# Two-layer modulated latent/context backbone with FFN, gMLP and attention

A Trainium2 kernel in Tile, and a series of changes to it. Each change is traced through the code, then its result is given.

Each sublayer multiplies normalized, modulated activations by streamed weights, in PSUM banks, then adds a gated result to the residual `z` and normalizes it in `End`. Operands are split into a high and a low `F32R` half; `split_later` writes the high half at once and queues the low half until `flush`, and `products` issues three matmuls per operand pair. `Acts` keeps some activations on chip and spills the rest to DRAM, `feed` reads them back into `q` tiles, and `prepare` splits them into `acts` boxes. Between matmuls `fill` advances the modulation vectors and runs functions delayed by `later`. The framework derives the waits that the data needs from the order in which accesses are written, and pinned engines keep that order.

## The inputs

The reference program's inputs, by name, type and shape:

~~~text
x: float32 [1, 512, 1024]
c: float32 [1, 1024]
ctx: float32 [1, 256, 1024]
c_ctx: float32 [1024]
w_mod: float32 [2, 1024, 9216]
b_mod: float32 [2, 9216]
ln_g: float32 [2, 3, 1024]
ln_b: float32 [2, 3, 1024]
ffn_w_in: float32 [2, 2, 1024, 5632]
ffn_w_out: float32 [2, 2, 2816, 1024]
gmlp_w_in: float32 [1, 1024, 6144]
gmlp_ln_g: float32 [1, 3072]
gmlp_ln_b: float32 [1, 3072]
gmlp_w_s: float32 [1, 8, 128, 128]
gmlp_b_s: float32 [1, 8, 128]
gmlp_w_out: float32 [1, 3072, 1024]
attn_w_qkv: float32 [1, 1024, 1536]
attn_q_norm: float32 [1, 128]
attn_k_norm: float32 [1, 128]
attn_w_o: float32 [1, 1024, 1024]
~~~

## The kernel

This version passes the check below. Parts that the changes do not touch are left out, as marked.

~~~python
from contextlib import ExitStack, contextmanager, nullcontext
import concourse.bass as bass
import concourse.tile as tile
from concourse import bass_isa, mybir
from concourse.masks import make_identity
F32 = mybir.dt.float32
F32R = mybir.dt.float32r
AF = mybir.ActivationFunctionType
ALU = mybir.AluOpType
AX = mybir.AxisListType
P = 128
D = 1024
KD = D // P
LAT = 512
CTX = 256
NB_LAT = LAT // P
NB_CTX = CTX // P
NB = NB_LAT + NB_CTX
TOK = LAT + CTX
DEPTH = 2
N_MOD = 9
D_FF = 2816
GMLP_HALF = 3072
GMLP_CH = GMLP_HALF // P
GMLP_GROUPS = 8
HEAD_DIM = 128
N_HEADS = 8
N_KV = 2
GRID_W = 64
ALPHA = (2.0 * DEPTH) ** 0.25
LN_EPS = 1e-5
Z_EPS = LN_EPS / ALPHA**2
RMS_EPS = 1e-6
FF = D_FF // P
W_BUFS = 8
RAW_BUFS = 6
MRAW_BUFS = 3
ZRAW_BUFS = 3
READ_LATER, TURN_LATER = 4, 7
FIRST_OPEN = [(2, 0), (3, 0), (4, 0)]
SECOND_OPEN = [(2, 1), (0, 0), (3, 1), (1, 0), (4, 1), (0, 1), (5, 0), (1, 1), (5, 1)]
OPEN = [(0, 0), (1, 0), (0, 1), (2, 0), (1, 1), (3, 0), (2, 1), (4, 0), (3, 1), (5, 0), (4, 1), (5, 1)]
OPENED = 6
KEPT, READ_BACK = 4, 10
KEPT_LAT, READ_BACK_LAT = 12, 9
AHEAD = 3
CLOSE, CLOSE_LAT = 6, 4
HALF = 3
HT = HALF * P
MOD_PLAN = [
    [(0, 2), (0, 3), (0, 4)],
    [(0, 5), (0, 6), (0, 7), (0, 8), (1, 0), (1, 1)],
    [(1, 5), (1, 2), (1, 3)],
# ... lines 54 to 58 left out
    def __init__(self, tc, engine):
        self.tc, self.engine = tc, engine
    def __getattr__(self, name):
        f = getattr(self.engine, name)
        def call(*args, **kwargs):
            return self.tc.keep_in_program_order(f(*args, **kwargs))
        return call
class Backbone:
# ... lines 67 to 71 left out
    def run(self):
        tc = self.tc
        with (
            tc.tile_pool(name="const", bufs=1) as self.const,
            tc.tile_pool(name="main", bufs=1) as self.main,
            tc.tile_pool(name="small", bufs=2) as self.small,
            tc.tile_pool(name="dram", bufs=1, space=bass.MemoryType.DRAM) as self.dram,
        ):
            with ExitStack() as self.psum_stack:
                self.psum_layout(0)
                self.body()
    def psum_layout(self, pairs):
        self.psum_stack.close()
        pool = self.tc.tile_pool(name=f"psum{pairs}", bufs=8 - 2 * pairs, space=bass.MemoryType.PSUM)
        self.psum, self.pairs = self.psum_stack.enter_context(pool), pairs
    def bank(self):
        return self.psum.tile([P, 512], F32, tag="ps", name="ps")
    def pair(self):
        return self.psum.tile([P, 1024], F32, tag="pp", bufs=self.pairs, name="pp")
    def box(self, name, dt=F32R):
        return self.main.tile([P, 3072], dt, tag="box", bufs=9, name=name)
    def q(self, *shape):
        return self.main.tile([P, *shape], F32, tag="q", bufs=6, name="q")
    def sm(self, shape, name, bufs=4, dt=F32):
        if shape == [P]:
            name, bufs = "s512", 3
        return self.small.tile([P, *shape], dt, tag=name, name=name, bufs=bufs)
    def mm(self, out, lhsT, rhs, start, stop, **kw):
        self.pe.matmul(out, lhsT, rhs, start=start, stop=stop, **kw)
    def tp(self, out, in_):
        n = in_.shape[0]
        self.pe.transpose(out, in_, self.ident[0:n, 0:n])
    def split(self, hi, lo, src):
        i = self.act.copy(hi, src)
        self.dve.tensor_tensor(lo, src, hi.bitcast(F32), ALU.subtract)
        return i.ins
    def split_later(self, hi, lo, src, key=None):
        self.act.copy(hi, src)
        self.lows.append((key, lambda: self.dve.tensor_tensor(lo, src, hi.bitcast(F32), ALU.subtract)))
    def flush(self):
        lows, self.lows = self.lows, []
        for _, f in lows:
            f()
    def slot(self, post, n=1, fills=0):
        self.flush()
        self.pump(n)
        if self.combining is not None:
            if next(self.combining, self) is self:
                self.combining = None
        else:
            self.fill(fills)
        post()
    def rstd(self, var, n, mul=None, eps=LN_EPS):
        ve = self.sm([n], f"ve{n}")
        rs = self.sm([n], f"rs{n}", 8 if n == 4 else 4)
        if mul is None:
            self.dve.tensor_scalar(ve, var, eps, None, ALU.add)
        else:
            self.dve.tensor_scalar(ve, var, mul, eps, ALU.mult, ALU.add)
        self.last_rstd = self.nc.gpsimd.tensor_tensor(rs, ve, self.mhalf[:, 0:1].to_broadcast([P, n]), ALU.pow).ins
        return rs
    def weight_order(self):
        io = self.io
        jobs = []
        def ffn(l, s, strassen=True, kernel_start=False):
            wi = io["ffn_w_in"][l, s].rearrange("(k p) f -> p k f", p=P)
            wo = io["ffn_w_out"][l, s]
            def cut(o, f, half):
                return wi[:, 4 * half : 4 * half + 4, o + f * P : o + f * P + P]
            start = FIRST_OPEN + SECOND_OPEN if kernel_start else OPEN
# ... lines 142 to 155 left out
        def piece(wo, f, half):
            return wo[f * P : f * P + P, half * 512 : half * 512 + 512]
        def out(wo, order, n):
            for x in range(0, len(order), n):
                jobs.append(("u", [piece(wo, f, half) for half in range(2) for f in order[x : x + n]]))
        def through(wo, n):
            for half, order in enumerate(Acts.orders(n, KEPT, READ_BACK)):
                jobs.append(("u", [piece(wo, f, half) for f in order]))
# ... lines 164 to 191 left out
    def load_raw(self):
        while self.raw_live < RAW_BUFS and self.wsrc:
            src = self.wsrc.pop(0)
            raw = self.main.tile([P, 512], F32, tag="raw", bufs=RAW_BUFS, name="raw")
# ... lines 196 to 199 left out
    def take(self):
        self.load_raw()
        return self.wraw.pop(0)
    def drop(self, n):
        self.raw_live -= n
        self.load_raw()
    def sums(self):
        return self.main.tile([P, 512], F32, tag="sums", bufs=2, name="sums")
    def unit_of(self, src):
        w = self.main.tile([P, 2, 512], F32R, tag="w", bufs=W_BUFS, name="w")
# ... lines 210 to 213 left out
    def units(self, jobs):
        dve = self.dve
        for kind, srcs in jobs:
# ... lines 217 to 244 left out
            yield w
    def pump(self, most=9):
        while self.wlive + self.reserve < W_BUFS and most:
            w = next(self.unit, None)
            if w is None:
                return
            self.wready.append(w)
            self.wlive += 1
            most -= 1
    def weights(self, n):
        while len(self.wready) < n:
            assert self.wlive + self.reserve < W_BUFS
            self.pump(1)
        out, self.wready = self.wready[:n], self.wready[n:]
        if any(key is w for key, _ in self.lows for w in out):
            self.flush()
        return out
    def release(self, n):
        self.wlive -= n
    def filler_raw(self):
        while len(self.mraw) < MRAW_BUFS and self.mseq:
            raw = self.main.tile([P, 512], F32, tag="mraw", bufs=MRAW_BUFS, name="mraw")
            self.sp.dma_start(raw, self.mseq.pop(0))
            self.mraw.append(raw)
    def next_raw(self):
        self.filler_raw()
        return self.mraw.pop(0)
    def zplace(self):
        return self.main.tile([P, 512], F32, tag="zraw", bufs=ZRAW_BUFS, name="zraw")
    def acc(self):
        return self.main.tile([P, 512], F32, tag="acc", bufs=4, name="acc")
    def mod_unit(self, l, i):
        nc, io = self.nc, self.io
        nconds = self.nconds(l, i)
        m = self.mods[l, i] = self.dram.tile([2, D], F32, name=f"mod{l}{i}")
        for c in range(nconds):
            nc.gpsimd.dma_start(m[c : c + 1, :], io["b_mod"][l, i * D : i * D + D].unsqueeze(0))
        for half in range(2):
            accs = [self.acc() for _ in range(nconds)]
            for k in range(KD):
                raw, dve = self.next_raw(), self.dve
                for c in range(nconds):
                    cs = self.cs[:, c * KD + k : c * KD + k + 1]
                    if k:
                        dve.scalar_tensor_tensor(accs[c], raw, cs, accs[c], ALU.mult, ALU.add)
                    else:
                        dve.tensor_scalar(accs[c], raw, cs, None, ALU.mult)
                self.filler_raw()
                if k < KD - 1:
                    yield
            s = slice(half * 512, half * 512 + 512)
            for c in range(nconds):
                nc.gpsimd.partition_all_reduce(accs[c], accs[c], P, bass_isa.ReduceOp.add)
                nc.gpsimd.dma_start(m[c : c + 1, s], accs[c][0:1, :], accum_op=ALU.add)
            yield
        self.mod_sent.add((l, i))
        if i % 3 == 2:
            self.mod_done.add((l, i))
        elif {(l, i - i % 3), (l, i - i % 3 + 1)} <= self.mod_sent:
            self.later(READ_LATER, lambda: self.mod_columns(l, i - i % 3))
    def nconds(self, l, i):
        return 2 if (l, i) < (1, 5) else 1
    def mod_columns(self, l, i):
        n = self.nconds(l, i)
        srcs = [self.mods[l, x][c : c + 1, :] for c in range(n) for x in (i, i + 1)]
        view = self.modT[l][:, 0:n, i * KD : (i + 2) * KD]
        f = self.columns(view, [s.rearrange("o d -> (o d)") for s in srcs])
        assert TURN_LATER > READ_LATER
        def finish():
            f()
            self.mod_done.update({(l, i), (l, i + 1)})
        self.later(TURN_LATER - READ_LATER, finish)
    def later(self, n, f):
        self.pending.append([n, f])
    def residual(self, prev, nblocks):
        for b in range(nblocks):
            self.sp.dma_start(self.z[b], self.zsrc[b])
        if prev is None:
            return
        for half in range(2):
            s = slice(half * 512, half * 512 + 512)
            rows = []
            for name in ("ln_g", "ln_b"):
                row = self.zplace()
                src = self.io[name][prev[0], prev[1], s].unsqueeze(0)
                self.sp.dma_start(row, src.to_broadcast([P, 512]))
                rows.append(row)
            for _ in range(2 if half else 4):
                yield
            for b in range(nblocks):
                z = self.z[b][:, s]
                self.dve.tensor_tensor(z, z, rows[0], ALU.mult)
                self.dve.tensor_tensor(z, z, rows[1], ALU.add)
                yield
    def residual_begin(self, prev, nblocks):
        self.zsum = [self.dram.tile([P, D], F32, name=f"zsum{b}") for b in range(nblocks)]
        self.z_begun = {(b, half) for b in range(nblocks) for half in range(2)}
        bias = self.io["ln_b"][prev[0], prev[1]].unsqueeze(0).to_broadcast([P, D])
        for b in range(nblocks):
            self.nc.gpsimd.dma_start(self.zsum[b], bias)
        self.zgain = [self.acc(), self.acc()]
        for half, gain in enumerate(self.zgain):
            src = self.io["ln_g"][prev[0], prev[1], half * 512 : half * 512 + 512]
            self.sp.dma_start(gain, src.unsqueeze(0).to_broadcast([P, 512]))
        self.zseq = [(b, half) for half in range(2) for b in range(nblocks)]
        self.zraw = []
        self.z_raw()
    def z_raw(self):
        while len(self.zraw) < ZRAW_BUFS - 1 and self.zseq:
            b, half = self.zseq.pop(0)
            raw = self.zplace()
# ... lines 356 to 368 left out
    def begin_sublayer(self, n):
# ... lines 370 to 378 left out
        self.filler = (s for u in mods for s in u)
    def fill(self, n=1):
        for _ in range(n):
            with self.behind():
                for x in self.pending:
                    x[0] -= 1
                due = [x for x in self.pending if x[0] < 0]
                self.pending = [x for x in self.pending if x[0] >= 0]
                for _, f in due:
                    f()
                next(self.filler, None)
# ... lines 390 to 396 left out
    def need(self, *units):
        for u in units:
            while u not in self.mod_done:
                self.fill()
    def load_gate(self, l, i, nblocks):
        self.need((l, i))
        gate = self.main.tile([P, 2, D], F32, tag="gate", bufs=1, name="gate")
        for c in range(2 if nblocks > NB_LAT else 1):
            self.sp.dma_start(gate[:, c], self.mods[l, i][c : c + 1, :].to_broadcast([P, D]))
        self.gate = gate
    def mod_vectors(self, l, i, nconds, prev):
        dve = self.dve
        A = self.sm([2, KD], "modA", 2)
        B = self.sm([2, KD], "modB", 2)
        shift = self.modT[l][:, 0:nconds, i * KD : (i + 1) * KD]
        scale = self.modT[l][:, 0:nconds, (i + 1) * KD : (i + 2) * KD]
        a, b = A[:, 0:nconds], B[:, 0:nconds]
        dve.tensor_scalar(a, scale, 1.0, None, ALU.add)
        r = prev * KD
        bT = self.lnT[:, 1, r : r + KD].unsqueeze(1).to_broadcast([P, nconds, KD])
        gT = self.lnT[:, 0, r : r + KD].unsqueeze(1).to_broadcast([P, nconds, KD])
        dve.tensor_tensor(b, a, bT, ALU.mult)
        dve.tensor_tensor(b, b, shift, ALU.add)
        dve.tensor_tensor(a, a, gT, ALU.mult)
        self.A, self.B = A, B
# ... lines 422 to 433 left out
    def new_comb(self, name):
        self.comb[name] = self.box("comb")[:, :].rearrange("p (x k t) -> p x k t", x=2, k=4)
# ... lines 436 to 441 left out
    def hk(self, x, k):
        return self.h[x][k // 4][:, k % 4]
# ... lines 444 to 479 left out
    def combine(self):
# ... lines 481 to 490 left out
        for n in range(HALF):
# ... lines 492 to 506 left out
            t4.append(cut(self.main.tile([P, 512], F32, tag="mraw", bufs=MRAW_BUFS, name="t4")))
# ... lines 508 to 544 left out
        for n in range(HALF):
            low("B22", n, h2[n])
    def norm_stats(self, st):
        mv = self.sm([2], "mv")
        self.dve.bn_aggr(mv, st)
        return mv, self.rstd(mv[:, 1:2], 1, eps=Z_EPS)
    def norm_bias(self, mv, rs):
        nb = self.sm([1], "nb")
        self.dve.scalar_tensor_tensor(nb, mv[:, 0:1], -1.0, rs, ALU.mult, ALU.mult)
        return nb
    def products(self, ps, b, acts, ws, first=True, last=True):
        n = len(acts)
        for f in range(n):
            ahi, alo = acts[f](b)
            w = ws[f]
            self.mm(ps, ahi, w[:, 0], first and f == 0, False)
            self.mm(ps, ahi, w[:, 1], False, False)
            self.mm(ps, alo, w[:, 0], False, last and f == n - 1)
    def gated(self, b, half, ps, factor, tmp=None):
        s = slice(half * 512, half * 512 + 512)
        if tmp is None:
# ... lines 566 to 568 left out
        return tmp
    def accumulate(self, b, half, acts, ws, factor):
        ps = self.bank()
        self.products(ps, b, acts, ws)
        self.add_to_z(b, half, self.gated(b, half, ps, factor))
    def add_gated(self, b, half, ps, factor, st):
        z = self.z[b][:, half * 512 : half * 512 + 512]
        self.dve.tensor_tensor(z, z, self.gated(b, half, ps, factor), ALU.add)
        self.dve.bn_stats(st[:, half], z)
    def close(self, b, banks, acts, ws, factor, st, first=True):
        n = len(acts)
        for half in range(2):
            self.products(banks[half], b, acts, ws[half * n : half * n + n], first)
        return [lambda half=half: self.add_gated(b, half, banks[half], factor, st) for half in range(2)]
    def stats(self, nblocks):
        st = self.sm([NB, 2, 6], "st", 1)
        return [st[:, b] for b in range(nblocks)]
    def out_proj(self, acts, l, i, factor, end, prev, gate_at=2):
        self.pin(True)
        n = acts.n
        orders = acts.orders(n, KEPT, READ_BACK)
        acts.feed(0, 3)
        self.new_z(NB)
        residual = iter(())
        st = self.stats(NB)
        banks, adds = {}, []
        for half, order in enumerate(orders):
            body = n - CLOSE * half
            for x in range(body):
                f = order[x]
                (w,) = self.weights(1)
                for b in range(NB):
                    if not x:
                        if half:
                            z = self.z[b][:, 0:512]
                            adds.append((b, z, self.gated(b, 0, banks[b], factor)))
                        banks[b] = self.bank()
                    self.products(banks[b], b, [acts.of(f)], [w], x == 0, x == n - 1)
                    if b == 2:
                        self.flush()
                        self.pump(1)
                        acts.prepare(half, x + AHEAD)
                self.release(1)
                self.flush()
                if not half and x == 1:
                    residual = self.residual(prev, NB)
                    next(residual, None)
                if not half and x == gate_at:
                    self.load_gate(l, i + 2, NB)
                if adds and x:
                    b, z, tmp = adds.pop(0)
                    self.dve.tensor_tensor(z, z, tmp, ALU.add)
                    self.dve.bn_stats(st[b][:, 0], z)
                else:
                    next(residual, None)
                if not half or x > 3:
                    acts.feed(half, 3 - half)
                if half or x < n - 2:
                    self.fill(1)
        rest = [acts.of(f) for f in orders[1][n - CLOSE :]]
        ws = self.weights(CLOSE)
        self.flush()
        self.pump()
        self.pin(False)
        def closing(b):
            self.products(banks[b], b, rest, ws, False)
            if b == NB - 1:
                self.release(CLOSE)
                self.pump()
            return [lambda: self.add_gated(b, 1, banks[b], factor, st[b])], st[b]
        end.run(NB, closing)
    def out_proj_latent(self, acts, l, i, factor, end, prev):
# ... lines 641 to 646 left out
        for x in range(n - CLOSE_LAT):
            ws = self.weights(2)
            for b in range(NB_LAT):
                for half in range(2):
                    if not x:
                        banks[b, half] = self.bank()
                    self.products(banks[b, half], b, [acts.of(order[x])], ws[half : half + 1], x == 0, False)
                if b % 2:
                    self.flush()
                    self.pump(1)
                    if b == 1:
                        acts.prepare(0, x + AHEAD)
                        next(residual, None)
            self.release(2)
            acts.feed(0, 4)
            if x == 1:
                residual = self.residual(prev, NB_LAT)
                next(residual, None)
                self.load_gate(l, i + 2, NB_LAT)
        for x in range(n - CLOSE_LAT, n):
            acts.prepare(0, x)
        rest = [acts.of(f) for f in order[n - CLOSE_LAT :]]
        ws = self.weights(2 * CLOSE_LAT)
        self.flush()
        self.pin(False)
        st = self.stats(NB_LAT)
        def closing(b):
            return self.close(b, [banks[b, 0], banks[b, 1]], rest, ws, factor, st[b], False), st[b]
        end.run(NB_LAT, closing)
    def hook(self):
        if self.hooks:
            self.hooks.pop(0)()
    def product(self, ps, name, go_on=False):
        (w,) = self.weights(1)
        while name not in self.made:
            next(self.combining, None)
        c = self.comb[name]
        for k in range(4):
# ... lines 685 to 690 left out
    def part_bank(self):
        return self.bank()[:, 0:HT]
# ... lines 693 to 704 left out
    def new_pieces(self, f):
        if f in (0, 2):
            if f == 2:
                t = self.main.tile([P, 4, HT], F32, tag="gate", bufs=1, name="pieces")
# ... lines 709 to 721 left out
    def tile_strassen(self, place, opened, fills):
        act, dve = self.act, self.dve
        T1, T2 = slice(0, HT), slice(HT, TOK)
        temp = lambda: self.q(512)[:, 0:HT]
        def step(ps, name, post, go_on=False, fills=0):
            self.product(ps, name, go_on)
            self.slot(post, 2, fills)
            self.release(1)
# ... lines 730 to 760 left out
        step(b3, "B22", second, True)
    def ffn(self, l, i, nblocks, end, prev):
        if not self.begun:
            self.opening(OPEN)
# ... lines 765 to 772 left out
    def pin(self, on):
        self.flush()
        self.slots = on
        self.dve = Pinned(self.tc, self.nc.vector) if on else self.nc.vector
        self.act = Pinned(self.tc, self.nc.scalar) if on else self.nc.scalar
    def in_proj(self, out, ws, cols, first=True, last=True):
        for x, w in enumerate(ws):
            for kk in range(4):
# ... lines 781 to 785 left out
    def opening_latent(self):
        ws = [self.weights(4) for _ in range(2)]
        banks = [[self.bank(), self.bank()] for _ in range(2)]
        early, late = slice(0, 2 * P), slice(2 * P, LAT)
        def part(n, cols):
            for x in range(2):
                self.in_proj(banks[n][x][:, cols], ws[n][2 * x : 2 * x + 2], cols)
# ... lines 793 to 802 left out
        self.pump()
    def ffn_latent(self, l, i, nblocks, end, prev):
        acts = Acts(self, FF, LAT, KEPT_LAT, READ_BACK_LAT, f"act{l}{i}_")
        cols = slice(0, LAT)
# ... lines 807 to 836 left out
    def token_proj(self, blocks, evacuate, fills=1, between=None):
        banks = {}
        def part(w, k, b):
            s = slice(b * P, b * P + P)
            hh, hl = self.hk(0, k)[:, s], self.hk(1, k)[:, s]
            self.mm(banks[b], hh, w[:, 0], k == 0, False)
            self.mm(banks[b], hh, w[:, 1], False, False)
            self.mm(banks[b], hl, w[:, 0], False, k == KD - 1)
        if self.hooks:
            groups = [blocks[:2], blocks[2:4], blocks[4:]]
        elif between is not None:
            groups = [blocks[:3], blocks[3:]]
            self.hooks = [between]
        else:
            groups = [blocks]
        if len(groups) > 1:
            ws = self.weights(KD)
        for group in groups:
            for b in group:
                banks[b] = self.bank()
            for k in range(KD):
                w = ws[k] if len(groups) > 1 else self.weights(1)[0]
                for b in group:
                    part(w, k, b)
                    if k == KD - 1:
                        if b == group[0]:
                            self.flush()
                        evacuate(b, banks[b])
                self.flush()
                if group is groups[-1]:
                    self.release(1)
                    if k < KD - 1:
                        self.pump(2)
                    self.fill(fills + int(fills and k == 4))
            self.hook()
        self.pump(2)
    def gmlp(self, l, i, nblocks, end, prev):
        nc, io, dve, act = self.nc, self.io, self.dve, self.act
        CC = GMLP_HALF // 512
        spill = [self.dram.tile([TOK, 512], F32, name=f"v_spill{cc}") for cc in range(CC)]
        vst = [self.const.tile([P, CC, 6], F32, name=f"vst{b}") for b in range(NB)]
        vbox = self.box("v", F32)
        bias = vbox[:, 3 * TOK : 3 * TOK + 4 * P].rearrange("p (n t) -> p n t", n=4)
        vbox = vbox[:, 0 : 3 * TOK].rearrange("p (n b t) -> p n b t", n=3, b=NB)
        def group(g):
            wg = self.sm([P], "w_s")
            self.sp.dma_start(wg, io["gmlp_w_s"][0, g])
            bs, r = bias[:, g % 2], bias[:, 2 + g % 2]
            self.sp.dma_start(bs, io["gmlp_b_s"][0, g].unsqueeze(0).to_broadcast([P, P]))
            yield
            ps = self.bank()
            self.tp(ps[:, 0:P], wg)
            wT = self.main.tile([P, 2, P], F32R, tag="sums", bufs=2, name="w_sT")
            self.split(wT[:, 0], wT[:, 1], ps[:, 0:P])
            yield
            ps = self.bank()
            self.mm(ps[:, 0 : 2 * P], self.ones, wT, True, True)
            dve.tensor_copy(r, ps[:, 0:P])
            dve.tensor_tensor(r, r, ps[:, P : 2 * P], ALU.add)
            yield wT, r, bs
        for cc in range(CC):
            def evacuate(b, ps):
                v = self.q(512)
                self.act.activation(v, ps, AF.Gelu)
                self.dve.bn_stats(vst[b][:, cc], v)
                nc.gpsimd.dma_start(spill[cc][b * P : b * P + P, :], v)
            if not cc:
                self.filler_raw()
            if cc == CC - 1:
                following = group(0)
                next(following)
            self.pin(cc > 0)
            self.token_proj(range(NB), evacuate)
        self.pin(False)
        next(following)
        grp = next(following)
        acts = Acts(self, GMLP_CH, TOK, KEPT, READ_BACK, f"act{l}{i}_")
        nbox = self.box("vn")[:, :].rearrange("p (n x b t) -> p n x b t", n=2, x=2, b=NB)
        sbox = self.box("su", F32)[:, :].rearrange("p (n t) -> p n t", n=4)
        vraw = []
        def fetch(j):
            if j < GMLP_CH:
                vr = vbox[:, j % 3]
                src = spill[j // 4][:, (j % 4) * P : (j % 4) * P + P].rearrange("(b p) c -> p b c", p=P)
                self.sp.dma_start(vr, src)
                vraw.append((j, vr))
        def normed(on_act=NB):
# ... lines 924 to 935 left out
        var = self.const.tile([P, NB], F32, name="v_var")
        mean = self.const.tile([P, NB], F32, name="v_mean")
# ... lines 938 to 943 left out
        nb = self.const.tile([P, NB], F32, name="v_nb")
# ... lines 945 to 956 left out
        def project():
            ws = self.weights(2)
            banks = [self.part_bank(), self.part_bank()]
            for x, ps in enumerate(banks):
                self.in_proj(ps, ws, slice(x * HT, x * HT + HT))
            self.release(2)
            return banks
        vns = [normed(3)]
        for j in range(GMLP_CH):
            g = j // 3
            if j % 3 == 0:
                if j:
                    grp = grp_next
                following = group(g + 1) if g + 1 < GMLP_GROUPS else iter((None, None, None))
            wT, r, bs = grp
            grp_next = next(following)
            vn = vns.pop(0)
            if not j:
                us = [project(), project()]
            mix = spatial(vn, wT)
            if j and j + 1 < GMLP_CH:
                us.append(project())
            banks = us.pop(0)
            fetch(j + 2)
            m, done = acts.place(j)
            base = self.sm([P], "base", 2)
            dve.scalar_tensor_tensor(base, r, self.sguT[:, GMLP_CH + j : GMLP_CH + j + 1], bs, ALU.mult, ALU.add)
            gain = self.sguT[:, j : j + 1]
# ... lines 985 to 996 left out
            for x, ps in enumerate(banks):
                cols = slice(x * HT, x * HT + HT)
                act.activation(u[:, cols], ps, AF.Gelu)
                to = (u if m is None else m)[:, cols]
                dve.tensor_tensor(to, u[:, cols], S[:, cols], ALU.mult)
                done(cols, to)
                self.flush()
            with nullcontext() if j else self.tc.issue_after(self.last_split):
                self.pump()
        self.out_proj(acts, l, i, 1.0, end, prev)
    def rms(self, x, nh):
        sq = self.q(512)[:, 0 : nh * P]
        self.act.activation(sq, x, AF.Square)
        ss = self.sm([nh], f"ss{nh}")
        self.dve.tensor_reduce(ss, sq.rearrange("p (h d) -> p h d", d=P), AX.X, ALU.add)
        return self.rstd(ss, nh, mul=1.0 / HEAD_DIM, eps=RMS_EPS)
    def rope(self, x, b):
        dve = self.dve
        t = self.rope_t[:, b].unsqueeze(1).to_broadcast([P, N_KV, 2, 64])
        w = self.q(2, N_KV, 2, 64)
        x1, x2 = x[:, :, 0:64], x[:, :, 64:128]
# ... lines 1018 to 1021 left out
    def rope_tables(self):
        self.rope_q = []
        for n in range(2):
            t = self.main.tile([P, NB_LAT, 2, 64], F32, tag="sums", bufs=2, name="rope_q")
# ... lines 1026 to 1029 left out
    def rope_gain(self, x, b):
# ... lines 1031 to 1037 left out
        dve.tensor_tensor(x2, w[0][:, :, 1], w[1][:, :, 0], ALU.add)
    def transposed(self, src, dst):
        n = len(src)
        ps = self.bank()
# ... lines 1042 to 1045 left out
    def attention(self, l, i, nblocks, end, prev):
# ... lines 1047 to 1070 left out
        def q_proj(half, **kw):
            self.token_proj(
                range(NB_LAT),
                lambda b, ps: act.copy(q_tok[half][b], ps[:, :].rearrange("p (h d) -> p h d", d=P)),
                1,
                **kw,
            )
        def q_norm(half, b):
            q = q_tok[half][b]
            q_rs[half, b] = self.rms(q.rearrange("p h d -> p (h d)"), 4)
            self.rope_gain(q, b)
        def new_qT(half, p):
            box = self.box("qT")
            qT[half, p] = box[:, 0:2048].rearrange("p (x h t) -> p x h t", x=2, h=4)
            boxes.append(box)
            o_t[len(boxes) - 1] = box[:, 2048:3072].rearrange("p (x t) -> p x t", x=2)
        def q_transposed(half, b):
            o = slice((b % 2) * P, (b % 2) * P + P)
            dst = [qT[half, b // 2][:, x, :, o] for x in range(2)]
            for h in range(4):
                qT_of[4 * half + h, b] = [d[:, h] for d in dst]
            self.transposed([q_tok[half][b][:, h] for h in range(4)], dst)()
        def k_transposed(x):
            for b0 in (0, 3):
                self.transposed(
                    [ks[:, b, x * P : x * P + P] for b in range(b0, b0 + 3)],
                    [
                        kT[:, x, t, b0 * P : (b0 + 3) * P].rearrange("p (n t) -> p n t", t=P)
                        for t in range(2)
                    ],
                )()
# ... lines 1102 to 1132 left out
        GROUPS = ((0, 4), (4, NB))
# ... lines 1134 to 1165 left out
        def first_scores():
            for b in range(2):
                q_transposed(0, b)
            for n in range(AHEAD):
                state[n] = softmax(*scores(n))
        AHEAD, PAIRS = 3, 2
        state, o_t, qT, boxes, q_rs = {}, {}, {}, [], {}
        q_proj(0)
        new_qT(0, 0)
        for b in range(NB_LAT):
            q_norm(0, b)
        self.psum_layout(PAIRS)
        q1 = self.main.tile([P, NB_LAT, 4, P], F32, tag="gate", bufs=1, name="q_tok")
        q_tok.append([q1[:, b] for b in range(NB_LAT)])
        for x in range(N_KV):
            k_transposed(x)
        q_proj(1, between=first_scores)
        new_qT(0, 1)
        for b in (2, 3):
            q_transposed(0, b)
        new_qT(1, 0)
        new_qT(1, 1)
        pT = [self.box("pT")[:, :].rearrange("p (x t c) -> p x t c", x=2, t=NB) for _ in range(2)]
        out_at = {17: (0,), 19: (1,), 21: (2, 3)}
        queue = []
        def step():
            if queue and next(queue[0], self) is self:
                queue.pop(0)
                step()
# ... lines 1195 to 1230 left out
        st = self.stats(nblocks)
        def closing(b):
            if b == 1:
                while queue:
                    step()
            banks = [self.bank(), self.bank()]
            return self.close(b, banks, outputs(1), wo, 1.0, st[b]), st[b]
        end.run(NB_LAT, closing)
        self.release(8)
    def setup(self):
        nc, io, const = self.nc, self.io, self.const
        self.ident = const.tile([P, P], F32, name="ident")
        make_identity(nc, self.ident)
        one = const.tile([P, 1], F32, name="one")
        nc.gpsimd.memset(one, 1.0)
        self.mhalf = const.tile([P, 1], F32, name="mhalf")
        nc.gpsimd.memset(self.mhalf, -0.5)
        self.cs = const.tile([P, 2 * KD], F32, name="cs")
        self.modT = [const.tile([P, 2, N_MOD * KD], F32, name=f"modT{l}") for l in range(DEPTH)]
        self.lnT = const.tile([P, 2, DEPTH * 3 * KD], F32, name="lnT")
        self.sguT = const.tile([P, 2 * GMLP_CH], F32, name="sguT")
        self.qk_gain = const.tile([P, 2, P], F32, name="qk_gain")
        self.ones = const.tile([P, P], F32R, name="ones")
        self.bT = const.tile([P, 2 * KD], F32, name="bT")
# ... lines 1255 to 1261 left out
        self.csr = const.tile([P, KD, 4], F32R, name="csr")
        cs = self.cs[:, :].rearrange("p (c k) -> p k c", k=KD)
        self.last_split = self.split(self.csr[:, :, 0:2], self.csr[:, :, 2:4], cs)
    def columns(self, dst, srcs, func=None):
        rows = self.sm([P], "rows", 2)
        n = 0
        for s in srcs:
            s = s.rearrange("(k p) -> k p", p=P)
            self.sp.dma_start(rows[n : n + s.shape[0], :], s)
            n += s.shape[0]
        def finish():
            ps = self.bank()
            self.tp(ps[:, 0:n], rows[0:n, :])
            if func is None:
                src = ps[:, 0:n]
                if len(dst.shape) == 3:
                    src = src.rearrange("p (a b) -> p a b", a=dst.shape[1])
                self.dve.tensor_copy(dst, src)
            else:
                self.act.activation(dst, ps[:, 0:n], func)
        return finish
    def vectors_rest(self):
        io = self.io
        def read(*args):
            self.later(READ_LATER, self.columns(*args))
        for t, name in enumerate(("ln_g", "ln_b")):
            read(self.lnT[:, t], [io[name].rearrange("l j d -> (l j d)")])
        for t, name in enumerate(("attn_q_norm", "attn_k_norm")):
            self.sp.dma_start(self.qk_gain[:, t], io[name].to_broadcast([P, P]))
        def rest():
            read(self.sguT, [io["gmlp_ln_g"][0], io["gmlp_ln_b"][0]])
            self.dve.tensor_scalar(self.qk_gain[:, 0], self.qk_gain[:, 0], HEAD_DIM ** -0.5, None, ALU.mult)
        self.later(READ_LATER + 1, rest)
        yield
    def start(self):
        io, act, dve = self.io, self.act, self.dve
        Q = D // 4
        self.new_h("s")
        A = self.A = self.sm([2, KD], "modA", 2)
        B = self.B = self.modT[0][:, :, 0:KD]
# ... lines 1302 to 1341 left out
            def finish():
                for x, ps in enumerate(banks):
                    k = 2 * q + x
                    h32 = self.h32[:, k // 4, k % 4]
                    sc, bi = A[:, 0, k : k + 1], B[:, 0, k : k + 1]
                    if x == 0:
                        act.activation(h32, ps[:, 0:HT], AF.Identity, bias=bi, scale=sc)
                    else:
                        dve.tensor_scalar(h32, ps[:, 0:HT], sc, bi, ALU.mult, ALU.add)
                    c = self.comb["B11" if k < 4 else "B21"]
                    self.split(c[:, 0, k % 4], c[:, 1, k % 4], h32)
# ... lines 1353 to 1402 left out
class Acts:
    def __init__(self, k, n, ntok, keep, back, name):
        self.k, self.n, self.ntok, self.back = k, n, ntok, back
        self.per, self.keep, self.free = 3072 // (2 * ntok), keep, n - keep
        self.dram = [k.dram.tile([P, ntok], F32, name=f"{name}{f}") for f in range(self.free)]
# ... lines 1408 to 1411 left out
    def orders(n, keep, back):
        kept, free = list(range(n - keep, n)), list(range(n - keep))
        return kept + free, free[-back:] + free[:-back] + kept
    def parts(self):
        box = self.k.box("acts")
        return box[:, :].rearrange("p (n x t) -> p n x t", n=self.per, x=2)
    def place(self, f):
        k = self.k
        if f < self.free:
# ... lines 1421 to 1423 left out
            to = self.stage[:, x * self.ntok : (x + 1) * self.ntok]
            def done(cols, src):
                if cols.stop == self.ntok:
                    k.pool.dma_start(self.dram[f], to)
# ... lines 1428 to 1431 left out
        m = self.at[f] = self.last[:, x]
        return None, lambda cols, src: k.split_later(m[:, 0, cols], m[:, 1, cols], src)
    def feed(self, half, most):
        wanted = self.wanted[half]
        while len(self.raw) < most and wanted:
            f = wanted.pop(0)
            parts = []
            for o in range(0, self.ntok, self.width):
                raw = self.k.q(512)[:, 0 : self.width]
                cols = slice(o, o + self.width)
                self.k.pool.dma_start(raw, self.dram[f][:, cols])
                parts.append((cols, raw))
            self.raw[f] = parts
    def prepare(self, half, x):
        if x >= self.n:
            return
        f = self.order[half][x]
        if f in self.raw:
            if f % self.per == 0 or not self.fresh:
                self.box, self.fresh = self.parts(), self.per
            m = self.at[f] = self.box[:, self.per - self.fresh]
            self.fresh -= 1
            for cols, raw in self.raw.pop(f):
                self.k.split_later(m[:, 0, cols], m[:, 1, cols], raw)
    def of(self, f):
        m = self.at[f]
        return lambda b: (m[:, 0, b * P : b * P + P], m[:, 1, b * P : b * P + P])
class End:
    def __init__(self, k, n, l, j, nxt):
        self.k, self.n, self.l, self.j, self.nxt = k, n, l, j, nxt
    def begin(self, nblocks):
        k = self.k
        for _ in k.filler:
            pass
        if self.nxt is None:
            rows = k.box("rows", F32)
            self.g, self.b = rows[:, 0:D], rows[:, D : 2 * D]
            for t, name in ((self.g, "ln_g"), (self.b, "ln_b")):
                k.sp.dma_start(t, k.io[name][self.l, self.j].unsqueeze(0).to_broadcast([P, D]))
            return
        f, l, i, blocks, kind = self.nxt
        k.need((l, i), (l, i + 1))
        k.mod_vectors(l, i, 1 if kind == "l" else 2, self.l * 3 + self.j)
        k.new_h("s" if kind == "s" else "c", LAT if kind == "l" else TOK)
        k.zhat = [k.dram.tile([P, D], F32, name=f"zhat{self.n}_{b}") for b in range(blocks)]
        self.early = HALF if kind == "s" else NB_LAT
    def run(self, nblocks, close):
        self.begin(nblocks)
        (self.last if self.nxt is None else self.inner)(nblocks, close)
        self.k.zsrc = self.k.zhat
    def inner(self, nblocks, close):
        k = self.k
        lows = []
# ... lines 1485 to 1513 left out
        if k.kind != "s":
            made = min(self.early, nblocks - 1)
            k.hooks = [lambda b=b: k.make_h(b) for b in range(made, nblocks)]
    def last(self, nblocks, close):
        k = self.k
        late = None
        k.dve = Pinned(k.tc, k.nc.vector)
        for b in range(nblocks):
            adds, st = close(b)
            for add in adds:
                add()
            mv, rs = k.norm_stats(st)
            if late:
                late()
            nb = k.norm_bias(mv, rs)
            def late(b=b, rs=rs, nb=nb):
                cut = 512 if b < nblocks - 1 else 768
                for eng, s in ((k.dve, slice(0, cut)), (k.nc.gpsimd, slice(cut, D))):
                    z = k.z[b][:, s]
                    if b == nblocks - 1 and eng is k.dve:
                        eng.tensor_scalar(z, z, rs, nb, ALU.mult, ALU.add)
                    else:
                        k.act.activation(z, z, AF.Identity, bias=nb, scale=rs)
                    eng.tensor_tensor(z, z, self.g[:, s], ALU.mult)
                    eng.tensor_tensor(z, z, self.b[:, s], ALU.add)
                    k.sp.dma_start(k.io["out"][0, b * P : b * P + P, s], z)
        late()
def backbone(tc, io):
    Backbone(tc, io).run()
_INS = [
    "x", "c", "ctx", "c_ctx", "w_mod", "b_mod", "ln_g", "ln_b", "ffn_w_in", "ffn_w_out",
    "gmlp_w_in", "gmlp_ln_g", "gmlp_ln_b", "gmlp_w_s", "gmlp_b_s", "gmlp_w_out",
    "attn_w_qkv", "attn_q_norm", "attn_k_norm", "attn_w_o",
]
# ... lines 1548 to 1555 left out
def kernel(**inputs):
# ... lines 1557 to 1561 left out
    for name in _INS + ["rope"]:
        a = rope_table() if name == "rope" else np.ascontiguousarray(inputs[name])
        arrays[f"in_{name}_dram"] = a
        io[name] = nc.dram_tensor(
            f"in_{name}_dram", a.shape, mybir.dt.from_np(a.dtype), kind="ExternalInput"
        ).ap()
    io["out"] = nc.dram_tensor("out_0_dram", (1, LAT, D), F32, kind="ExternalOutput").ap()
# ... lines 1569 to 1573 left out
~~~

## The check

Each version is built for the chip and then run in the instruction-level simulator with its race detector on. The run must end, and the outputs must be finite and agree with the reference within bounds. A version can fail by a data race (a PSUM bank conflict among them), a semaphore race, a deadlock, NaN or inf, wrong values, a read of memory that it has not written, or a refusal by the build. The simulator fills memory that was never written with NaN and refuses most reads of bytes that still belong to an earlier tile. Tile gives a tile its slot at its first write; tiles of one tag take their slots in the order in which the code first writes them, while other ready work may be reordered; a deadlock over slots is found when the kernel is built.

## Change 1, to the kernel above

This one passes the check and is taken as given; a later change starts from it.

~~~diff
--- before.py
+++ after.py
@@ -1439,7 +1439,7 @@
             for o in range(0, self.ntok, self.width):
                 raw = self.k.q(512)[:, 0 : self.width]
                 cols = slice(o, o + self.width)
-                self.k.pool.dma_start(raw, self.dram[f][:, cols])
+                self.k.sp.dma_start(raw, self.dram[f][:, cols])
                 parts.append((cols, raw))
             self.raw[f] = parts
     def prepare(self, half, x):
@@ -1522,22 +1522,27 @@
             adds, st = close(b)
             for add in adds:
                 add()
-            mv, rs = k.norm_stats(st)
+            mv = k.sm([2], "mv")
+            k.dve.bn_aggr(mv, st)
+            rs = k.rstd(mv[:, 1:2], 1, eps=Z_EPS)
             if late:
                 late()
+            if b == nblocks - 1:
+                z, mu = k.z[b], mv[:, 0:1]
+                for s in (slice(0, 512), slice(512, D)):
+                    k.dve.scalar_tensor_tensor(z[:, s], z[:, s], mu, self.g[:, s], ALU.subtract, ALU.mult)
+                for s in (slice(0, 512), slice(512, D)):
+                    k.dve.scalar_tensor_tensor(z[:, s], z[:, s], rs, self.b[:, s], ALU.mult, ALU.add)
+                    k.sp.dma_start(k.io["out"][0, b * P : b * P + P, s], z[:, s])
+                break
             nb = k.norm_bias(mv, rs)
             def late(b=b, rs=rs, nb=nb):
-                cut = 512 if b < nblocks - 1 else 768
-                for eng, s in ((k.dve, slice(0, cut)), (k.nc.gpsimd, slice(cut, D))):
+                for eng, s in ((k.dve, slice(0, 512)), (k.nc.gpsimd, slice(512, D))):
                     z = k.z[b][:, s]
-                    if b == nblocks - 1 and eng is k.dve:
-                        eng.tensor_scalar(z, z, rs, nb, ALU.mult, ALU.add)
-                    else:
-                        k.act.activation(z, z, AF.Identity, bias=nb, scale=rs)
+                    k.act.activation(z, z, AF.Identity, bias=nb, scale=rs)
                     eng.tensor_tensor(z, z, self.g[:, s], ALU.mult)
                     eng.tensor_tensor(z, z, self.b[:, s], ALU.add)
                     k.sp.dma_start(k.io["out"][0, b * P : b * P + P, s], z)
-        late()
 def backbone(tc, io):
     Backbone(tc, io).run()
 _INS = [
~~~

## Change 2, on top of change 1

This one passes the check and is taken as given; later changes start from it.

~~~diff
--- before.py
+++ after.py
@@ -44,7 +44,7 @@
 KEPT, READ_BACK = 4, 10
 KEPT_LAT, READ_BACK_LAT = 12, 9
 AHEAD = 3
-CLOSE, CLOSE_LAT = 6, 4
+CLOSE, CLOSE_LAT = 6, 8
 HALF = 3
 HT = HALF * P
 MOD_PLAN = [
@@ -116,11 +116,12 @@
         self.flush()
         self.pump(n)
         if self.combining is not None:
+            post()
             if next(self.combining, self) is self:
                 self.combining = None
         else:
             self.fill(fills)
-        post()
+            post()
     def rstd(self, var, n, mul=None, eps=LN_EPS):
         ve = self.sm([n], f"ve{n}")
         rs = self.sm([n], f"rs{n}", 8 if n == 4 else 4)
@@ -278,7 +279,7 @@
         nconds = self.nconds(l, i)
         m = self.mods[l, i] = self.dram.tile([2, D], F32, name=f"mod{l}{i}")
         for c in range(nconds):
-            nc.gpsimd.dma_start(m[c : c + 1, :], io["b_mod"][l, i * D : i * D + D].unsqueeze(0))
+            self.pool.dma_start(m[c : c + 1, :], io["b_mod"][l, i * D : i * D + D].unsqueeze(0))
         for half in range(2):
             accs = [self.acc() for _ in range(nconds)]
             for k in range(KD):
@@ -341,7 +342,7 @@
         self.z_begun = {(b, half) for b in range(nblocks) for half in range(2)}
         bias = self.io["ln_b"][prev[0], prev[1]].unsqueeze(0).to_broadcast([P, D])
         for b in range(nblocks):
-            self.nc.gpsimd.dma_start(self.zsum[b], bias)
+            self.pool.dma_start(self.zsum[b], bias)
         self.zgain = [self.acc(), self.acc()]
         for half, gain in enumerate(self.zgain):
             src = self.io["ln_g"][prev[0], prev[1], half * 512 : half * 512 + 512]
@@ -663,16 +664,34 @@
                 residual = self.residual(prev, NB_LAT)
                 next(residual, None)
                 self.load_gate(l, i + 2, NB_LAT)
-        for x in range(n - CLOSE_LAT, n):
-            acts.prepare(0, x)
-        rest = [acts.of(f) for f in order[n - CLOSE_LAT :]]
-        ws = self.weights(2 * CLOSE_LAT)
+        st = self.stats(NB_LAT)
+        end.begin(NB_LAT)
+        x = n - CLOSE_LAT + AHEAD
+        ws = self.weights(CLOSE_LAT)
+        rest = order[n - CLOSE_LAT :]
+        for b in range(NB_LAT):
+            for k in range(0, CLOSE_LAT, 2):
+                fs = rest[k : k + 2]
+                self.products(banks[b, 0], b, [acts.of(f) for f in fs], ws[k : k + 2], False, k == CLOSE_LAT - 2)
+                self.flush()
+                if not b:
+                    acts.feed(0, 4)
+                    for _ in range(2):
+                        acts.prepare(0, x)
+                        x += 1
+                self.flush()
+                if b == NB_LAT - 1:
+                    self.release(2)
+                    self.pump(2)
+            self.add_gated(b, 0, banks[b, 0], factor, st[b])
+        self.flush()
+        ws = self.weights(CLOSE_LAT)
         self.flush()
         self.pin(False)
-        st = self.stats(NB_LAT)
         def closing(b):
-            return self.close(b, [banks[b, 0], banks[b, 1]], rest, ws, factor, st[b], False), st[b]
-        end.run(NB_LAT, closing)
+            self.products(banks[b, 1], b, [acts.of(f) for f in rest], ws, False)
+            return [lambda: self.add_gated(b, 1, banks[b, 1], factor, st[b])], st[b]
+        end.last(NB_LAT, closing)
     def hook(self):
         if self.hooks:
             self.hooks.pop(0)()
@@ -878,14 +897,17 @@
         vbox = self.box("v", F32)
         bias = vbox[:, 3 * TOK : 3 * TOK + 4 * P].rearrange("p (n t) -> p n t", n=4)
         vbox = vbox[:, 0 : 3 * TOK].rearrange("p (n b t) -> p n b t", n=3, b=NB)
+        ws_raw = {}
+        def load_ws(g):
+            if g < GMLP_GROUPS:
+                wg = ws_raw[g] = self.sm([P], "w_s")
+                self.sp.dma_start(wg, io["gmlp_w_s"][0, g])
         def group(g):
-            wg = self.sm([P], "w_s")
-            self.sp.dma_start(wg, io["gmlp_w_s"][0, g])
             bs, r = bias[:, g % 2], bias[:, 2 + g % 2]
             self.sp.dma_start(bs, io["gmlp_b_s"][0, g].unsqueeze(0).to_broadcast([P, P]))
             yield
             ps = self.bank()
-            self.tp(ps[:, 0:P], wg)
+            self.tp(ps[:, 0:P], ws_raw.pop(g))
             wT = self.main.tile([P, 2, P], F32R, tag="sums", bufs=2, name="w_sT")
             self.split(wT[:, 0], wT[:, 1], ps[:, 0:P])
             yield
@@ -903,13 +925,15 @@
             if not cc:
                 self.filler_raw()
             if cc == CC - 1:
+                load_ws(0)
                 following = group(0)
                 next(following)
+                self.later(4, lambda: next(following))
             self.pin(cc > 0)
             self.token_proj(range(NB), evacuate)
         self.pin(False)
-        next(following)
         grp = next(following)
+        load_ws(1)
         acts = Acts(self, GMLP_CH, TOK, KEPT, READ_BACK, f"act{l}{i}_")
         nbox = self.box("vn")[:, :].rearrange("p (n x b t) -> p n x b t", n=2, x=2, b=NB)
         sbox = self.box("su", F32)[:, :].rearrange("p (n t) -> p n t", n=4)
@@ -970,6 +994,8 @@
                 following = group(g + 1) if g + 1 < GMLP_GROUPS else iter((None, None, None))
             wT, r, bs = grp
             grp_next = next(following)
+            if j % 3 == 2:
+                load_ws(g + 2)
             vn = vns.pop(0)
             if not j:
                 us = [project(), project()]
@@ -1003,6 +1029,7 @@
                 self.flush()
             with nullcontext() if j else self.tc.issue_after(self.last_split):
                 self.pump()
+            self.fill(int(0 < j < GMLP_CH - 1))
         self.out_proj(acts, l, i, 1.0, end, prev)
     def rms(self, x, nh):
         sq = self.q(512)[:, 0 : nh * P]
@@ -1172,14 +1199,16 @@
         state, o_t, qT, boxes, q_rs = {}, {}, {}, [], {}
         q_proj(0)
         new_qT(0, 0)
-        for b in range(NB_LAT):
-            q_norm(0, b)
         self.psum_layout(PAIRS)
         q1 = self.main.tile([P, NB_LAT, 4, P], F32, tag="gate", bufs=1, name="q_tok")
         q_tok.append([q1[:, b] for b in range(NB_LAT)])
         for x in range(N_KV):
             k_transposed(x)
+        for b in range(2):
+            q_norm(0, b)
         q_proj(1, between=first_scores)
+        for b in range(2, NB_LAT):
+            q_norm(0, b)
         new_qT(0, 1)
         for b in (2, 3):
             q_transposed(0, b)
~~~

## Change 3, on top of change 2

~~~diff
--- before.py
+++ after.py
@@ -656,7 +656,7 @@
                     self.flush()
                     self.pump(1)
                     if b == 1:
-                        acts.prepare(0, x + AHEAD)
+                        acts.prepare(0, x + AHEAD + 1)
                         next(residual, None)
             self.release(2)
             acts.feed(0, 4)
@@ -679,7 +679,6 @@
                     for _ in range(2):
                         acts.prepare(0, x)
                         x += 1
-                self.flush()
                 if b == NB_LAT - 1:
                     self.release(2)
                     self.pump(2)
~~~

The change makes the main loop of `out_proj_latent` prepare activations one step further ahead and removes the `flush` that follows the `prepare` calls in its closing loop. Two things are to be checked: whether every low half that `split_later` queues for `rest` is written before `products` reads it, and whether the closing loop's starting `x` leaves each activation prepared exactly once and in time.

`n` is `FF` = 22 and `CLOSE_LAT` is 8, so the main loop ends at x = 13 and `rest` holds positions 14 to 21. Trip 13 now prepares position 17, and the flush at b = 3 writes its low half. For b = 0 the closing loop goes on so. At k = 0 `products` reads 14 and 15, the flush finds no activation's low half, and 17 and 18 are asked for. At k = 2 it reads 16 and 17, the flush writes the low half of 18, and 19 and 20 are prepared. At k = 4 `products` takes 18 and 19 ahead of that trip's flush.

The closing loop still starts at `x = n - CLOSE_LAT + AHEAD`, 17. That position has left `raw`, so its second `prepare` does nothing and no activation is split twice. The idle call leaves 19 to trip k = 2, after that trip's only flush. Its subtraction is still in `lows` when `self.mm(ps, alo, w[:, 0], ...)` reads `m[:, 1]` in the `acts` box. Those bytes still belong to the earlier occupant of the reused `box` slot.

Verdict: it reads memory that it has not written, or goes out of bounds.

Result: the version read memory that it had not written, or went out of bounds.

~~~text
RuntimeError: Attempt to read data for sbuf tensor acts_26188 (id: 3357) accessed memory that's potentially conflicting with
  - acts_24779 (line 92, 
~~~

## Change 4, on top of change 2

~~~diff
--- before.py
+++ after.py
@@ -330,7 +330,7 @@
                 src = self.io[name][prev[0], prev[1], s].unsqueeze(0)
                 self.sp.dma_start(row, src.to_broadcast([P, 512]))
                 rows.append(row)
-            for _ in range(2 if half else 4):
+            for _ in range(1 if half else 3):
                 yield
             for b in range(nblocks):
                 z = self.z[b][:, s]
@@ -626,6 +626,8 @@
                     acts.feed(half, 3 - half)
                 if half or x < n - 2:
                     self.fill(1)
+        for _ in residual:
+            pass
         rest = [acts.of(f) for f in orders[1][n - CLOSE :]]
         ws = self.weights(CLOSE)
         self.flush()
@@ -656,7 +658,7 @@
                     self.flush()
                     self.pump(1)
                     if b == 1:
-                        acts.prepare(0, x + AHEAD)
+                        acts.prepare(0, x + AHEAD + 1)
                         next(residual, None)
             self.release(2)
             acts.feed(0, 4)
@@ -664,16 +666,17 @@
                 residual = self.residual(prev, NB_LAT)
                 next(residual, None)
                 self.load_gate(l, i + 2, NB_LAT)
+        for _ in residual:
+            pass
         st = self.stats(NB_LAT)
         end.begin(NB_LAT)
-        x = n - CLOSE_LAT + AHEAD
+        x = n - CLOSE_LAT + AHEAD + 1
         ws = self.weights(CLOSE_LAT)
         rest = order[n - CLOSE_LAT :]
         for b in range(NB_LAT):
             for k in range(0, CLOSE_LAT, 2):
                 fs = rest[k : k + 2]
                 self.products(banks[b, 0], b, [acts.of(f) for f in fs], ws[k : k + 2], False, k == CLOSE_LAT - 2)
-                self.flush()
                 if not b:
                     acts.feed(0, 4)
                     for _ in range(2):
@@ -1468,7 +1471,7 @@
             for o in range(0, self.ntok, self.width):
                 raw = self.k.q(512)[:, 0 : self.width]
                 cols = slice(o, o + self.width)
-                self.k.sp.dma_start(raw, self.dram[f][:, cols])
+                self.k.pool.dma_start(raw, self.dram[f][:, cols])
                 parts.append((cols, raw))
             self.raw[f] = parts
     def prepare(self, half, x):
@@ -1551,27 +1554,22 @@
             adds, st = close(b)
             for add in adds:
                 add()
-            mv = k.sm([2], "mv")
-            k.dve.bn_aggr(mv, st)
-            rs = k.rstd(mv[:, 1:2], 1, eps=Z_EPS)
+            mv, rs = k.norm_stats(st)
             if late:
                 late()
-            if b == nblocks - 1:
-                z, mu = k.z[b], mv[:, 0:1]
-                for s in (slice(0, 512), slice(512, D)):
-                    k.dve.scalar_tensor_tensor(z[:, s], z[:, s], mu, self.g[:, s], ALU.subtract, ALU.mult)
-                for s in (slice(0, 512), slice(512, D)):
-                    k.dve.scalar_tensor_tensor(z[:, s], z[:, s], rs, self.b[:, s], ALU.mult, ALU.add)
-                    k.sp.dma_start(k.io["out"][0, b * P : b * P + P, s], z[:, s])
-                break
             nb = k.norm_bias(mv, rs)
             def late(b=b, rs=rs, nb=nb):
-                for eng, s in ((k.dve, slice(0, 512)), (k.nc.gpsimd, slice(512, D))):
+                cut = 512 if b < nblocks - 1 else 768
+                for eng, s in ((k.dve, slice(0, cut)), (k.nc.gpsimd, slice(cut, D))):
                     z = k.z[b][:, s]
-                    k.act.activation(z, z, AF.Identity, bias=nb, scale=rs)
+                    if b == nblocks - 1 and eng is k.dve:
+                        eng.tensor_scalar(z, z, rs, nb, ALU.mult, ALU.add)
+                    else:
+                        k.act.activation(z, z, AF.Identity, bias=nb, scale=rs)
                     eng.tensor_tensor(z, z, self.g[:, s], ALU.mult)
                     eng.tensor_tensor(z, z, self.b[:, s], ALU.add)
                     k.sp.dma_start(k.io["out"][0, b * P : b * P + P, s], z)
+        late()
 def backbone(tc, io):
     Backbone(tc, io).run()
 _INS = [
~~~

The change prepares activations one step earlier in `out_proj_latent` with one fewer `flush`, shortens and drains `residual`, returns `feed` to `pool`, and restores the earlier `End.last`. Two things are to be checked: whether each activation in `rest` has both halves written before `products` reads them, and whether each `feed` DMA on `pool` obtains its `q` slot without waiting on work queued behind it.

`rest` is positions 14 to 21 of 22. Trip x = 13 prepares 17, and the flush at b = 3 writes its low half. The closing loop starts at 18. For b = 0, k = 0 multiplies 14 and 15, prepares 18 and 19, and the remaining flush writes their low halves. At k = 2 it multiplies 16 and 17, then prepares and flushes 20 and 21. At k = 4 it reads 18 and 19, at k = 6 it reads 20 and 21, and positions from 22 return at `if x >= self.n`.

Positions 12 to 21 are read back. After trip 13 six are popped and four lie in `raw`, so the closing `feed` issues nothing. In the main loop it follows the b = 3 flush and holds four 512-column tiles in six `q` slots. In `out_proj` three activations make six tiles, and in the second half four tiles stand beside at most two `gated` results. The readers that free a slot are written ahead of the `pool` DMA and need nothing behind it.

In `out_proj_latent`, `residual` yields 3 + 4 + 1 + 4 = 12 times for 13 `next` calls, then is drained.

Verdict: it passes the check.

Result: the version passed the check.

## Change 5, on top of change 2

~~~diff
--- before.py
+++ after.py
@@ -656,7 +656,7 @@
                     self.flush()
                     self.pump(1)
                     if b == 1:
-                        acts.prepare(0, x + AHEAD)
+                        acts.prepare(0, x + AHEAD + 1)
                         next(residual, None)
             self.release(2)
             acts.feed(0, 4)
@@ -666,14 +666,13 @@
                 self.load_gate(l, i + 2, NB_LAT)
         st = self.stats(NB_LAT)
         end.begin(NB_LAT)
-        x = n - CLOSE_LAT + AHEAD
+        x = n - CLOSE_LAT + AHEAD + 1
         ws = self.weights(CLOSE_LAT)
         rest = order[n - CLOSE_LAT :]
         for b in range(NB_LAT):
             for k in range(0, CLOSE_LAT, 2):
                 fs = rest[k : k + 2]
                 self.products(banks[b, 0], b, [acts.of(f) for f in fs], ws[k : k + 2], False, k == CLOSE_LAT - 2)
-                self.flush()
                 if not b:
                     acts.feed(0, 4)
                     for _ in range(2):
@@ -1551,27 +1550,22 @@
             adds, st = close(b)
             for add in adds:
                 add()
-            mv = k.sm([2], "mv")
-            k.dve.bn_aggr(mv, st)
-            rs = k.rstd(mv[:, 1:2], 1, eps=Z_EPS)
+            mv, rs = k.norm_stats(st)
             if late:
                 late()
-            if b == nblocks - 1:
-                z, mu = k.z[b], mv[:, 0:1]
-                for s in (slice(0, 512), slice(512, D)):
-                    k.dve.scalar_tensor_tensor(z[:, s], z[:, s], mu, self.g[:, s], ALU.subtract, ALU.mult)
-                for s in (slice(0, 512), slice(512, D)):
-                    k.dve.scalar_tensor_tensor(z[:, s], z[:, s], rs, self.b[:, s], ALU.mult, ALU.add)
-                    k.sp.dma_start(k.io["out"][0, b * P : b * P + P, s], z[:, s])
-                break
             nb = k.norm_bias(mv, rs)
             def late(b=b, rs=rs, nb=nb):
-                for eng, s in ((k.dve, slice(0, 512)), (k.nc.gpsimd, slice(512, D))):
+                cut = 512 if b < nblocks - 1 else 768
+                for eng, s in ((k.dve, slice(0, cut)), (k.nc.gpsimd, slice(cut, D))):
                     z = k.z[b][:, s]
-                    k.act.activation(z, z, AF.Identity, bias=nb, scale=rs)
+                    if b == nblocks - 1 and eng is k.dve:
+                        eng.tensor_scalar(z, z, rs, nb, ALU.mult, ALU.add)
+                    else:
+                        k.act.activation(z, z, AF.Identity, bias=nb, scale=rs)
                     eng.tensor_tensor(z, z, self.g[:, s], ALU.mult)
                     eng.tensor_tensor(z, z, self.b[:, s], ALU.add)
                     k.sp.dma_start(k.io["out"][0, b * P : b * P + P, s], z)
+        late()
 def backbone(tc, io):
     Backbone(tc, io).run()
 _INS = [
~~~

The change prepares activations one step earlier in `out_proj_latent`, removes the `flush` directly after `products` in its closing loop, and restores the earlier `End.last` with its final `late()`. Two things are to be checked: whether each activation in `rest` has both halves written before `products` reads them, and whether `late` normalizes and stores every column of every block once, from that block's `rs` and `nb`.

The main loop ends at x = 13, where position 17 is prepared at b = 1 and its low half is written by the flush at b = 3. `rest` is positions 14 to 21, and the closing loop starts at x = 18. For b = 0, trip k = 0 multiplies 14 and 15, prepares 18 and 19, then meets the remaining `self.flush()`. Trip k = 2 multiplies 16 and 17, then prepares and flushes 20 and 21. Trips k = 4 and k = 6 multiply 18 to 21, whose halves were both written in an earlier trip. Positions 22 and up return at once, and blocks 1 to 3 reread finished boxes.

In `End.last`, `late` binds `b`, `rs` and `nb` as defaults. Trip b + 1 calls it for blocks 0, 1 and 2 before the name is redefined, and the final `late()` serves block 3. Its slices are `0:cut` and `cut:D` with `cut` 512, or 768 for block 3, so they meet without overlap. `activation` or `tensor_scalar` forms `z * rs + nb` once, with `nb` the mean times minus `rs`, and each slice is stored once.

Verdict: it passes the check.

Result: the version passed the check.
